# A change to a kernel

A Trainium2 kernel in raw Bass. Each change is traced through the code before it is run; then its result is given, and at the end why.

## The inputs

From the reference program:

~~~python
D_MODEL = 1024
BATCH = 1
SEQ = 256
DEPTH = 2
PLE_DIM = 256
D_FF = 2816
LN_EPS = 1e-5
DEEPNORM_ALPHA = (2 * DEPTH) ** 0.25
DEEPNORM_BETA = (8 * DEPTH) ** -0.25
MACARON_W = 0.5
RW_HEADS = 8
RW_HEAD = 64
RW_WIDTH = RW_HEADS * RW_HEAD
RW_DECAY_LORA = 64
RW_AAA_LORA = 64
RW_GATE_LORA = 160
RW_GN_EPS = 1e-5 * RW_HEAD
GLA_HEADS = 4
GLA_DK = 64
GLA_DV = 128
GLA_GATE_LORA = 16
GLA_GATE_NORM = 16.0
GLA_CHUNK = 64
GDN_HEADS = 4
GDN_DK = 128
GDN_DV = 128
GDN_CONV = 4
GDN_CHUNK = 64
HEAD_NORM_EPS = 1e-6
L2_EPS = 1e-6
N_BRANCH = 3
BRANCH_WIDTH = 512
RW_SPLITS = (RW_WIDTH, RW_WIDTH, RW_WIDTH, RW_DECAY_LORA, RW_AAA_LORA, RW_GATE_LORA)
GLA_SPLITS = (GLA_HEADS * GLA_DK, GLA_HEADS * GLA_DK, GLA_HEADS * GLA_DV, GLA_GATE_LORA, GLA_HEADS * GLA_DV)
GDN_QKV = GDN_HEADS * (2 * GDN_DK + GDN_DV)
GDN_SPLITS = (GDN_QKV, GDN_HEADS, GDN_HEADS, GDN_HEADS * GDN_DV)
RW_IN = sum(RW_SPLITS)
D_IN = sum(GROUP_SPLITS)
GRID_W = 64
CTX_LEN = 256
N_MIXERS = 2
def setup_inputs(seed=0):
    out = dict(first_inputs(seed))
    for name, value in second_inputs(seed + 1).items():
        if name != "x":
            out[name + "_2"] = value
    return out
def setup_inputs(seed=0):
    import zlib
    import numpy as np
    out = dict(_drawn_inputs(seed))
    spreads = {}
    factors = {'rw_w2': 8.0,
     'rw_a0': 8.0,
     'rw_a2': 3.638,
     'rw_k_k': 8.0,
     'rw_k_a': 8.0,
     'rw_r_k': 3.361,
     'rw_gn_g': 8.0,
     'rw_gn_b': 8.0,
     'gla_gk_w2': 8.0,
     'gla_norm_g': 8.0,
     'gdn_a_log': 3.57,
     'gdn_norm_g': 8.0,
     'ctx_2': 2.802,
     'norm_mix_w_2': 3.761,
     'attn_q_norm_2': 8.0,
     'attn_k_norm_2': 8.0,
     'hgrn_out_norm_2': 6.819,
     'norm_ffn_w_2': 3.311}
    for name, (base, spread) in spreads.items():
        noise = np.random.default_rng([zlib.crc32(name.encode()), seed]).standard_normal(out[name].shape)
        drawn = base * np.exp(spread * noise) if base else spread * noise
        out[name] = jnp.asarray(drawn.astype(out[name].dtype))
    for name, factor in factors.items():
        out[name] = (out[name] * factor).astype(out[name].dtype)
    return out
~~~

## The kernel

This version passes the check below. Parts that the changes do not touch are left out, as marked.

~~~python
from contextlib import ExitStack
import numpy as np
import concourse.bass as bass
from concourse import mybir
F32 = mybir.dt.float32
U32 = mybir.dt.uint32
ACT = mybir.ActivationFunctionType
ALU = mybir.AluOpType
AX = mybir.AxisListType
P = 128
D = 1024
KT = D // P
SEQ = 256
# ... lines 14 to 21 left out
RING = 3
# ... lines 23 to 31 left out
        self.wait_ge, self.sem_inc = eng.wait_ge, eng.sem_inc
    def up(self, sem, n=1):
        self.raised[sem.name] = self.raised.get(sem.name, 0) + n
        return n
    def sent(self, sem):
        return self.raised[sem.name]
    def due(self, sem, n=1):
        self.seen[sem.name] = self.seen.get(sem.name, 0) + n
        return self.seen[sem.name]
class Banks:
    def __init__(self, banks, filled, freed):
        self.banks, self.filled, self.freed = banks, filled, freed
        self.opened = self.taken = 0
    def next_free(self):
        return self.opened + 1
    def free_bank(self):
        self.opened += 1
        return self.banks[(self.opened - 1) % len(self.banks)]
    def next_filled(self):
        return self.taken + 1
    def filled_bank(self):
        self.taken += 1
        return self.banks[(self.taken - 1) % len(self.banks)]
def constants():
# ... lines 56 to 74 left out
    for name, m in parts.items():
        at[name] = (n, m.shape[1])
        cols.append(m.astype(np.float32))
# ... lines 78 to 82 left out
def two_blocks(nc, a, out):
    ctx = ExitStack()
    with ctx:
        def sb(name, shape, dt=F32):
            return ctx.enter_context(nc.sbuf_tensor(name, shape, dt))
        def sem(name):
            return ctx.enter_context(nc.semaphore(name))
        L_ready = sem("L_ready")
        PT_ready = sem("PT_ready")
# ... lines 92 to 94 left out
        act_step = sem("act_step")
# ... lines 96 to 132 left out
        dve_step = sem("dve_step")
# ... lines 134 to 172 left out
        max_ready = sem("max_ready")
# ... lines 174 to 179 left out
        p_T_ready = sem("p_T_ready")
        p_landed = sem("p_landed")
        ple_ready = sem("ple_ready")
# ... lines 183 to 188 stand in the diff
        qk_std_ready = sem("qk_std_ready")
        qk_tile_ready = sem("qk_tile_ready")
        qk_tile_turned = sem("qk_tile_turned")
# ... lines 192 to 230 left out
        products_kept = sem("products_kept")
        quarter_silu = sem("quarter_silu")
        x_sums = sem("x_sums")
# ... lines 234 to 240 stand in the diff
        xtok = sb("xtok", [P, 2, D])
        ctok = sb("ctok", [P, 2, D])
        xT = sb("xT", [P, KT, 512])
# ... lines 244 to 267 left out
        arena = sb("arena", [P, arena_cols])
# ... lines 269 to 279 left out
        block = ctx.enter_context(nc.Block())
# ... lines 281 to 288 left out
        def sp_program(eng):
            sp = Side(eng)
            blocks = [0]
            def load(*parts):
                n = blocks[0]
                eng.wait_ge(block_used, sp.due(block_used))
                for k0, c0, src in parts:
                    kk, w = src.shape[1], src.shape[2]
                    if k0 is None:
                        dst = ring[:, n % RING].rearrange("p k n -> p (k n)")[:, 0:kk * w].rearrange(
                            "p (k n) -> p k n", n=w)
                    else:
                        dst = ring[:, n % RING, k0:k0 + kk, c0:c0 + w]
                    eng.dma_start(dst, src).then_inc(block_landed[n % RING], 16)
                blocks[0] += 1
                block_parts.append(len(parts))
            def ffn(w_gate, g0, w_up, u0, w_down, modulation=None, marks=(), streams=1):
                mine = []
                ffn_blocks.append(mine)
                for b in range(FT // 2):
                    mine.append(blocks[0])
# ... lines 310 to 312 left out
                for half in range(2 * streams):
                    for k0 in range(0, FT, 8):
                        mine.append(blocks[0])
                        load((0, 0, k_rows(w_down, 512 * (half % 2), 512)[:, k0:min(k0 + 8, FT)]))
# ... lines 317 to 360 left out
        class Tensor(Side):
# ... lines 362 to 366 left out
            def mm(self, o, lhsT, rhs, start=True, stop=True):
                return self.e.matmul(o, lhsT, rhs, start=start, stop=stop, skip_group_check=True)
            def turn(self, o, x, n=P):
                return self.e.transpose(o, x, ident[0:n, 0:n])
# ... lines 371 to 388 left out
        def pe_turn_x(pe, tts, banks):
            for tt, src in tts:
                pe.wait_ge(x_ready, pe.due(x_ready))
                for q in range(2):
                    pe.wait_ge(banks[q].freed, banks[q].next_free())
                    bank = banks[q].free_bank()
                    for k in range(4):
                        kt = 4 * q + k
                        mm = pe.turn(bank[:, k * P:(k + 1) * P], src[:, kt * P:(kt + 1) * P])
                        if k == 3:
                            mm.then_inc(banks[q].filled, 1)
        def pe_T(pe, blk, banks, c0, widths, T=SEQ, x=None):
            x = xT if x is None else x
            per = 512 // T
            for g in range(0, len(widths), per):
                pe.wait_ge(banks.freed, banks.next_free())
                bank = banks.free_bank()
                mine = widths[g:g + per]
                for j, w in enumerate(mine):
                    for k in range(KT):
# ... lines 409 to 412 left out
                        if j == len(mine) - 1 and k == KT - 1:
                            mm.then_inc(banks.filled, 1)
                    c0 += w
        def pe_tok(pe, blk, banks, c0, w, lhs, tts=(0, 1), K=KT, start=True, last=True, opened=None):
            if opened is None:
                opened = []
                for _ in tts:
                    pe.wait_ge(banks.freed, banks.next_free())
                    opened.append(banks.free_bank())
            for tt, bank in zip(tts, opened):
                for k in range(K):
# ... lines 424 to 426 left out
                    if last and k == K - 1:
                        mm.then_inc(banks.filled, 1)
# ... lines 429 to 485 left out
        def pe_ffn7(pe, between, in_down=None):
# ... lines 487 to 529 left out
            for half in range(2 * w.streams):
                s, h = half // 2, 2 * passes_before(f) + half
                banks = psum[0:4] if half % 2 else psum[4:8]
# ... lines 533 to 570 left out
        def act_ffn7(act, between, in_down=None, between_streams=None):
# ... lines 572 to 595 left out
            for half in range(2 * w.streams):
# ... lines 597 to 601 left out
                banks = psum[0:4] if half % 2 else psum[4:8]
                act.wait_ge(down_products, 7 * h + 1)
                act.wait_ge(down_read, h)
                e.copy(w.kept[:, 0], banks[0][:, 0:256]).then_inc(down_kept, act.up(down_kept))
                act.wait_ge(down_kept, act.sent(down_kept))
                act.wait_ge(down_products, 7 * h + 4)
                e.copy(w.kept[:, 1], banks[3][:, 0:256]).then_inc(down_kept, act.up(down_kept))
# ... lines 609 to 635 left out
        def dve_ffn7(dve, apply, early_rows=None, in_down=None):
# ... lines 637 to 685 left out
            for half in range(2 * w.streams):
# ... lines 687 to 689 left out
                banks = psum[0:4] if half % 2 else psum[4:8]
# ... lines 691 to 705 left out
                def add(out_, a_, b_, done=dve_step):
                    v.tensor_tensor(out_, a_, b_, ALU.add).then_inc(done, dve.up(done))
                    dve.wait_ge(done, dve.sent(done))
# ... lines 709 to 740 left out
        def dve_residual_norm(dve, scale, gated=None, early=None):
# ... lines 742 to 775 left out
        def dve_normalize(dve, x, tt):
# ... lines 777 to 783 left out
            v.reciprocal(small[:, 4:5], small[:, 3:4]).then_inc(dve_step, dve.up(dve_step))
# ... lines 785 to 802 left out
        def dve_layer_norm(dve, l, n, scale, gated=None, early=None):
# ... lines 804 to 828 left out
        def act_ln_turn(act, l, n, tt, qs, between=None):
            for q in qs:
                act.wait_ge(to_act.filled, to_act.next_filled())
                bank = to_act.filled_bank()
                for k in range(4):
                    g, b = ln_gb(l, n, 4 * q + k)
                    ins = act.e.activation(xT[:, 4 * q + k, tt * P:(tt + 1) * P], bank[:, k * P:(k + 1) * P], ACT.Identity,
                                           scale=g, bias=b)
                    done = to_act.freed if k == 3 else act_step
                    ins.then_inc(done, act.up(done))
                    act.wait_ge(done, act.sent(done))
# ... lines 840 to 845 left out
        def dve_ln_turn(dve, l, n, tt, q):
            dve.wait_ge(to_dve.filled, to_dve.next_filled())
            bank = to_dve.filled_bank()
            for k in range(4):
# ... lines 850 to 852 left out
                done = to_dve.freed if k == 3 else dve_step
                ins.then_inc(done, dve.up(done))
                dve.wait_ge(done, dve.sent(done))
# ... lines 856 to 1068 left out
        def act_gate(act, half, tt, first=None, last=None):
# ... lines 1070 to 1083 left out
        def pe_branch(pe, between=None, turn_last=False):
            def turn(tt):
                pe.wait_ge(branch_ready, pe.due(branch_ready))
                pe.wait_ge(to_dve.freed, to_dve.next_free())
                bank = to_dve.free_bank()
                for k in range(4):
                    mm = pe.turn(bank[:, k * P:(k + 1) * P], br_tok[:, tt, k * P:(k + 1) * P])
                    if k == 3:
                        mm.then_inc(to_dve.filled, 1)
# ... lines 1093 to 1188 left out
        def act_mix(act, l):
# ... lines 1190 to 1201 left out
            for tt in range(2):
                act.wait_ge(to_act.filled, to_act.next_filled())
                bank = to_act.filled_bank()
                act.e.copy(gla_v[:, tt], bank[:]).then_inc(to_act.freed, act.up(to_act.freed))
# ... lines 1206 to 1213 left out
            act.e.copy(gla_lo[0:16, :], bank[0:16, 0:SEQ]).then_inc(to_act.freed, act.up(to_act.freed))
            act.wait_ge(to_act.freed, act.sent(to_act.freed))
            act.sem_inc(gla_in_ready, act.up(gla_in_ready))
            for tt in range(2):
                act.wait_ge(to_act.filled, to_act.next_filled())
                bank = to_act.filled_bank()
                act.e.copy(gdn_ab[:, tt], bank[:, 0:8]).then_inc(to_act.freed, act.up(to_act.freed))
# ... lines 1221 to 1241 left out
        def act_rwkv_inputs(act):
# ... lines 1243 to 1250 left out
            for dst, col, ready in ((sw, W0, sw_ready), (bT, A0, a_ready)):
                for pair in range(2):
                    act.wait_ge(to_act.filled, to_act.next_filled())
                    bank = to_act.filled_bank()
                    for j in range(2):
                        hp = 2 * pair + j
                        ins = act.e.activation(dst[:, hp], bank[:, j * SEQ:(j + 1) * SEQ], ACT.Sigmoid,
                                               bias=cols[:, col + hp:col + hp + 1])
# ... lines 1259 to 1265 left out
            for tt in range(2):
                act.wait_ge(to_act.filled, to_act.next_filled())
                bank = to_act.filled_bank()
                act.e.copy(g_tok[:, tt], bank[:]).then_inc(to_act.freed, act.up(to_act.freed))
                act.wait_ge(to_act.freed, act.sent(to_act.freed))
            act.sem_inc(g_ready, act.up(g_ready))
        def act_rwkv_exps(act):
            act.wait_ge(L_ready, act.due(L_ready))
            act.e.activation(eiL[:], eL[:], ACT.Exp, scale=RWK_C).then_inc(act_step, act.up(act_step))
            act.wait_ge(act_step, act.sent(act_step))
            act.e.activation(eL[:], eL[:], ACT.Exp, scale=-RWK_C).then_inc(act_step, act.up(act_step))
            act.wait_ge(act_step, act.sent(act_step))
            act.e.activation(eLx[:], eLx[:], ACT.Exp, scale=-RWK_C).then_inc(expL_ready, act.up(expL_ready))
# ... lines 1279 to 1519 left out
        def dve_solve(dve, AT, Tm, Um, Am):
# ... lines 1521 to 1532 left out
            for l in range(1, len(LEVELS)):
                for b in range(2):
# ... lines 1535 to 1537 left out
                    X = Tm[:, 4 * b:4 * b + 4]
# ... lines 1539 to 1541 left out
                    X = Um[:, 4 * b:4 * b + 4]
# ... lines 1543 to 1554 left out
        CHUNKS = (slice(0, C), slice(C, 2 * C))
# ... lines 1556 to 1590 left out
        def pe_rwkv(pe):
# ... lines 1592 to 1616 left out
            for tt in range(2):
# ... lines 1618 to 1652 left out
                for c in range(2):
# ... lines 1654 to 1658 left out
                    for h in range(8):
                        hp, par = h // 2, h % 2
# ... lines 1661 to 1677 left out
                    for h in range(8):
                        hp, par = h // 2, h % 2
# ... lines 1680 to 1685 left out
                    if (tt, c) != (1, 1):
                        pe.wait_ge(to_dve.freed, to_dve.next_free())
                        bank = to_dve.free_bank()
                        for h in range(8):
                            hp, par = h // 2, h % 2
# ... lines 1691 to 1716 left out
        def act_gla(act):
# ... lines 1718 to 1724 left out
            act.e.activation(gtmp, gtmp, ACT.Exp, scale=-1.0).then_inc(act_step, act.up(act_step))
            act.wait_ge(act_step, act.sent(act_step))
            act.e.activation(gtmp, gtmp, ACT.Ln, bias=1.0).then_inc(gk_log_ready, act.up(gk_log_ready))
            act.wait_ge(gk_log_ready, act.sent(gk_log_ready))
            act.wait_ge(gb_ready, act.due(gb_ready))
            act.e.activation(gE, gb, ACT.Exp, scale=1.0 / 16).then_inc(act_step, act.up(act_step))
            act.wait_ge(act_step, act.sent(act_step))
            act.e.activation(gkend, gkend, ACT.Exp, scale=1.0 / 16).then_inc(gE_ready, act.up(gE_ready))
# ... lines 1733 to 1737 left out
            for l, h in enumerate(LEVELS):
                fq, fk = halves(gF, h, True)
                act.wait_ge(diff_ready, act.due(diff_ready))
                act.e.activation(fq, fq, ACT.Exp, scale=1.0 / 16).then_inc(act_step, act.up(act_step))
                act.wait_ge(act_step, act.sent(act_step))
                act.e.activation(fk, fk, ACT.Exp, scale=-1.0 / 16).then_inc(decay_ready, act.up(decay_ready))
# ... lines 1744 to 1747 left out
        def dve_gla(dve):
# ... lines 1749 to 1778 left out
            for par in range(2):
                r_ = slice(64 * par, 64 * par + 64)
                v.tensor_tensor(gQb[r_, par], q[r_], gE[r_], ALU.mult).then_inc(dve_step, dve.up(dve_step))
# ... lines 1782 to 1803 left out
            for l, h in enumerate(LEVELS):
                dve.wait_ge(decay_ready, dve.due(decay_ready))
                for i, (dst, src) in enumerate(((gQ, q), (gkF, k))):
                    ins = v.tensor_tensor(halves(dst, h, True)[i], halves(src, h, True)[i], halves(gF, h, True)[i],
                                          ALU.mult)
                    done = level_ready if i else dve_step
                    ins.then_inc(done, dve.up(done))
                    dve.wait_ge(done, dve.sent(done))
# ... lines 1812 to 1860 left out
        def pe_gla(pe):
# ... lines 1862 to 1903 left out
            for tt in range(2):
                for c in range(2):
# ... lines 1906 to 1909 left out
                    for h in range(4):
                        hp, par = h // 2, h % 2
# ... lines 1912 to 1921 left out
                    for h in range(4):
                        hp, par = h // 2, h % 2
# ... lines 1924 to 1953 left out
        def act_gdn(act):
            e = act.e
            act.wait_ge(softplus_in_ready, act.due(softplus_in_ready))
            e.copy(dspread[0:8], ident[0:8, 0:8].unsqueeze(2).broadcast_to([8, 8, P])).then_inc(act_step, act.up(act_step))
            act.wait_ge(act_step, act.sent(act_step))
            e.activation(ea_s, ab_par[:, 0], ACT.Exp).then_inc(act_step, act.up(act_step))
            act.wait_ge(act_step, act.sent(act_step))
            e.activation(sp_s, sp_s, ACT.Exp, scale=-1.0).then_inc(act_step, act.up(act_step))
            act.wait_ge(act_step, act.sent(act_step))
            e.activation(sp_s, sp_s, ACT.Ln, bias=1.0).then_inc(softplus_log_ready, act.up(softplus_log_ready))
# ... lines 1964 to 1971 left out
            e.activation(ddec[:], ddec[:], ACT.Exp).then_inc(act_step, act.up(act_step))
            act.wait_ge(act_step, act.sent(act_step))
            e.activation(eG_s, G_s, ACT.Exp).then_inc(act_step, act.up(act_step))
            act.wait_ge(act_step, act.sent(act_step))
            e.activation(kend_s, kend_s, ACT.Exp).then_inc(act_step, act.up(act_step))
            act.wait_ge(act_step, act.sent(act_step))
            e.activation(eend_s, eend_s, ACT.Exp).then_inc(ddecay_ready, act.up(ddecay_ready))
# ... lines 1979 to 1995 left out
        def dve_conv(dve):
            v = nc.vector
            for t in range(12):
# ... lines 1999 to 2009 left out
                for s in (1, 2, 3):
                    ins = v.scalar_tensor_tensor(out=y[:, s:], in0=x[:, 0:SEQ - s], scalar=tap(3 - s), in1=y[:, s:],
                                                 op0=ALU.mult, op1=ALU.add)
                    done = conv_ready if s == 3 else dve_step
                    ins.then_inc(done, dve.up(done))
                    dve.wait_ge(done, dve.sent(done))
# ... lines 2016 to 2022 left out
        def dve_gdn(dve):
# ... lines 2024 to 2070 left out
            v.reciprocal(dss[0:8], dss[0:8]).then_inc(dnorm_inverse_ready, dve.up(dnorm_inverse_ready))
# ... lines 2072 to 2332 left out
        def act_ple_keep(act, dst, f, half, tt):
            act.wait_ge(to_act.filled, to_act.next_filled())
            bank = to_act.filled_bank()
            act.e.activation(dst[:, half, tt], bank[:], f).then_inc(to_act.freed, act.up(to_act.freed))
# ... lines 2337 to 2395 left out
        def pe_ada_turn(pe):
# ... lines 2397 to 2399 left out
            pe.turn(bank[:, 0:P], ada_rows[:, pe.ada % 2]).then_inc(to_act.filled, 1)
# ... lines 2401 to 2408 left out
        def act_ada_product(act, home=False):
            act.wait_ge(to_act.filled, to_act.next_filled())
            bank = to_act.filled_bank()
            act.e.copy(ada_rows[:, act.ada_rows % 2], bank[:, 0:P]).then_inc(to_act.freed, act.up(to_act.freed))
# ... lines 2413 to 2437 left out
        def act_turn_c(act):
# ... lines 2439 to 2449 left out
            act.e.copy(ln_cols, bank[:, 0:P]).then_inc(to_act.freed, act.up(to_act.freed))
# ... lines 2451 to 2481 left out
        def act_norm_evict(act, l, which, streams):
            for s in streams:
                for q in range(4):
                    act.wait_ge(to_act.filled, to_act.next_filled())
                    bank = to_act.filled_bank()
                    for j in range(2):
                        kt = 2 * q + j
                        sh = mod[:, l, (SH1, SH2)[which] * KT + kt, s:s + 1]
                        ins = act.e.activation(xT[:, kt, s * SEQ:(s + 1) * SEQ], bank[:, j * SEQ:(j + 1) * SEQ],
                                               ACT.Identity, scale=Amod[:, l, which, kt, s:s + 1], bias=sh)
# ... lines 2492 to 2498 left out
        def dve_rstd(dve, tt):
# ... lines 2500 to 2510 left out
            v.reciprocal(small[:, 4:5], small[:, 3:4]).then_inc(dve_step, dve.up(dve_step))
            dve.wait_ge(dve_step, dve.sent(dve_step))
        def dve_norm_tile(dve, s, tt, homes=None):
# ... lines 2514 to 2530 left out
        def dve_gate_diagonals(dve, l, which, streams, diag):
            for i, (s, q) in enumerate(gate_groups(streams)):
                k0 = which * KT + 4 * q
                ins = nc.vector.tensor_tensor(
                    diag[:, i].rearrange("p (k n) -> p k n", k=4), ident.unsqueeze(1).broadcast_to([P, 4, P]),
                    mod[:, l, k0:k0 + 4, s:s + 1].broadcast_to([P, 4, P]), ALU.mult)
# ... lines 2537 to 2548 left out
        def act_gate_rows(act, streams):
            for s, q in gate_groups(streams):
                act.wait_ge(to_act.filled, to_act.next_filled())
                bank = to_act.filled_bank()
                ins = act.e.copy(lnp[:, s, q * 512:(q + 1) * 512], bank[:])
# ... lines 2554 to 2556 left out
        def ffn_gated_residual(dve, tmp, norm=None):
            v = nc.vector
            def apply(s, half, tt, y, complete):
                if s == half == tt == 0:
                    dve.wait_ge(gate_rows_ready, dve.due(gate_rows_ready))
                c_ = slice(half * 512, (half + 1) * 512)
# ... lines 2563 to 2574 left out
        def pe_gate_rows(pe, streams, diag, banks=to_dve):
            for i in range(2 * len(streams)):
                pe.wait_ge(diag_ready, pe.due(diag_ready))
                pe.wait_ge(banks.freed, banks.next_free())
                bank = banks.free_bank()
                mm = pe.mm(bank[:], ones, diag[:, i])
                mm.then_inc(banks.filled, 1)
        def dve_gated_tile(dve, s, tt, half, tmp):
            v = nc.vector
            c_ = slice(half * 512, (half + 1) * 512)
# ... lines 2585 to 2605 left out
        gtmp7 = at(F_END + 2048 + 1536, 512)
        t = Bump(0)
        QKH = 20
# ... lines 2609 to 2620 stand in the diff
        am = at(t.o + QKH * 64 + P, 64)
        adiag = at(t.o + QKH * 64 + P + 64, 4, 512)
        QKV_ORDER = (2, 3, 0, 1)
        def pe_attention(pe):
            pe.wait_ge(xT_ready, pe.due(xT_ready))
            blks = []
            for n in range(5):
                for b in range(3 if n < 4 else 0):
                    if n == 0:
                        blks.append(pe.block())
                    pe_tok(pe, blks[b], to_act, 0, 512 if b < 2 else 256, x_lhs, (QKV_ORDER[n],))
# ... lines 2632 to 2635 left out
                    pe_norm_mod(pe, (0,))
                    continue
                if n == 1:
# ... lines 2639 to 2646 stand in the diff
                            o = (4 * q + k) * P
                            mm = pe.turn(bank[:, k * P:(k + 1) * P], src[:, o:o + P])
                            if k == 0:
# ... lines 2650 to 2652 left out
                if n == 3:
                    for tt in range(4):
                        pe_tok(pe, blks[2], to_act, 256, 256, x_lhs, (tt,))
# ... lines 2656 to 2723 stand in the diff
                if n < 4:
                    tt = QKV_ORDER[n]
                    for half in range(2):
                        act.wait_ge(to_act.filled, to_act.next_filled())
                        bank = to_act.filled_bank()
                        ins = e.copy(qk_tok[:, tt, half * 512:(half + 1) * 512], bank[:])
# ... lines 2730 to 2733 left out
                    e.copy(qk_tok[:, tt, 1024:1280], bank[:, 0:256]).then_inc(to_act.freed, act.up(to_act.freed))
                    act.wait_ge(to_act.freed, act.sent(to_act.freed))
                    act.sem_inc(qkv_ready, act.up(qkv_ready))
                if n == 0:
# ... lines 2738 to 2745 stand in the diff
                                         bank[:].rearrange("p (k t) -> p k t", k=4))
                            ins.then_inc(to_act.freed, act.up(to_act.freed))
                            act.wait_ge(to_act.freed, act.sent(to_act.freed))
                    act.sem_inc(qk_tile_turned, act.up(qk_tile_turned))
                if n < 4:
                    act.wait_ge(qk_var_ready, act.due(qk_var_ready))
                    e.activation(am[:, 0:20], am[:, 0:20], ACT.Sqrt).then_inc(qk_std_ready, act.up(qk_std_ready))
                    act.wait_ge(qk_std_ready, act.sent(qk_std_ready))
                if n == 3:
                    for tt in range(4):
                        act.wait_ge(to_act.filled, to_act.next_filled())
                        bank = to_act.filled_bank()
                        e.copy(av_tok[:, tt], bank[:, 0:256]).then_inc(to_act.freed, act.up(to_act.freed))
                        act.wait_ge(to_act.freed, act.sent(to_act.freed))
# ... lines 2760 to 2812 stand in the diff
                dve.wait_ge(qkv_ready, dve.due(qkv_ready))
                x = qk_tok[:, tt].rearrange("p (h n) -> p h n", n=64)
# ... lines 2815 to 2817 left out
                v.tensor_reduce(am[:, 0:20], sq3, AX.X, ALU.add).then_inc(dve_step, dve.up(dve_step))
                dve.wait_ge(dve_step, dve.sent(dve_step))
                ins = v.tensor_scalar(am[:, 0:20], am[:, 0:20], 1.0 / 64, 1e-6, ALU.mult, ALU.add)
# ... lines 2821 to 2823 left out
                v.reciprocal(am[:, 20:40], am[:, 0:20]).then_inc(dve_step, dve.up(dve_step))
                dve.wait_ge(dve_step, dve.sent(dve_step))
                ins = v.tensor_tensor(x, x, am[:, 20:40].unsqueeze(2).broadcast_to([P, QKH, 64]), ALU.mult)
# ... lines 2827 to 2834 left out
                if tt < 2:
                    x5 = qk_tok[:, tt].rearrange("p (h x e n) -> p h x e n", x=2, e=2, n=16)
                    x1, x2 = x5[:, :, :, 0], x5[:, :, :, 1]
                    n = QKH * 32
                    def table(i):
                        o = (2 * tt + i) * 32
                        return rope[:, o:o + 32].rearrange("p (x n) -> p x n", x=2).unsqueeze(1).broadcast_to([P, QKH, 2, 16])
# ... lines 2842 to 2853 left out
                    dve.wait_ge(dve_step, dve.sent(dve_step))
                    v.tensor_tensor(x2, tmp(2), tmp(3), ALU.add).then_inc(dve_step, dve.up(dve_step))
# ... lines 2856 to 2926 stand in the diff
        hz = [u(2, KT, SEQ), u(2, KT, SEQ)]
        hq = u(KT * SEQ)
# ... lines 2929 to 2966 left out
        def pe_hgrn(pe):
# ... lines 2968 to 2983 left out
            def first_state(back, values):
# ... lines 2985 to 2988 left out
                for b in range(2):
                    pe.wait_ge(to_dve.freed, to_dve.next_free())
                    bank = to_dve.free_bank()
                    for j in range(4):
                        s_ = slice((4 * b + j) * P, (4 * b + j + 1) * P)
# ... lines 2994 to 3016 left out
            for l in range(1 + len(LEVELS)):
                late_unit(l)
                pe.wait_ge(level_ready, pe.due(level_ready))
                for tt in range(2):
                    pe.wait_ge(to_dve.freed, to_dve.next_free())
                    bank = to_dve.free_bank()
                    for h in range(KT):
                        for c, r_ in enumerate(CHUNKS):
# ... lines 3025 to 3032 left out
            def inside_chunks(tt):
                for b in range(2):
                    pe.wait_ge(to_act.freed, to_act.next_free())
                    bank = to_act.free_bank()
                    readout[tt].append(bank)
                    for j in range(4):
                        h = 4 * b + j
                        for r_ in CHUNKS:
# ... lines 3041 to 3103 left out
        def act_hgrn(act):
            e = act.e
            def evict(dst, f=None):
                act.wait_ge(to_act.filled, to_act.next_filled())
                bank = to_act.filled_bank()
                src = bank[:] if len(dst.shape) == 2 else bank[:].rearrange("p (a t) -> p a t", a=2)
# ... lines 3110 to 3122 left out
            def ctx_decay():
                act.wait_ge(ctx_diff_ready, act.due(ctx_diff_ready))
                e.activation(hQ, hQ, ACT.Exp).then_inc(ctx_decay_ready, act.up(ctx_decay_ready))
# ... lines 3126 to 3157 left out
            def decay(back, h, q_half, diff, ready):
                q_part, k_part = halves(hF[back], h, not back)
                act.wait_ge(diff, ready)
                e.activation(q_part, q_part, ACT.Exp).then_inc(act_step, act.up(act_step))
                act.wait_ge(act_step, act.sent(act_step))
                e.activation(k_part, k_part, ACT.Exp, scale=-1.0).then_inc(decay_ready, act.up(decay_ready))
# ... lines 3164 to 3169 left out
            for back in range(2):
                act.wait_ge(gb_ready, act.due(gb_ready))
                e.activation(hkend[back], hkend[back], ACT.Exp).then_inc(gE_ready, act.up(gE_ready))
                act.wait_ge(gE_ready, act.sent(gE_ready))
            for back in range(2):
                e.activation(hF[back], hb[back], ACT.Exp).then_inc(gE_ready, act.up(gE_ready))
# ... lines 3176 to 3217 left out
        def dve_hgrn(dve):
# ... lines 3219 to 3224 left out
            def step(ins, done=dve_step):
                ins.then_inc(done, dve.up(done))
                dve.wait_ge(done, dve.sent(done))
# ... lines 3228 to 3370 left out
        def act_parameters(act):
# ... lines 3372 to 3374 left out
            act.e.copy(cols[:], bank[:, 0:P]).then_inc(act_step, act.up(act_step))
            act.wait_ge(act_step, act.sent(act_step))
            act.e.copy(lbc[:, 0:16], bank[:, P:P + 16]).then_inc(to_act.freed, act.up(to_act.freed))
# ... lines 3378 to 3380 left out
            act.e.activation(lbc[:, 0:16], lbc[:, 0:16], ACT.Exp).then_inc(lb_exp_ready, act.up(lb_exp_ready))
# ... lines 3382 to 3404 left out
        def dve_parameters(dve):
# ... lines 3406 to 3429 left out
            v.reciprocal(m_, m_).then_inc(dve_step, dve.up(dve_step))
# ... lines 3431 to 3616 left out
~~~

## The check

Each version is built for the chip and then run in the instruction-level simulator with its race detector on. The run must end, and the outputs must be finite and agree with the reference within bounds. A version can fail by a data race, a semaphore race, a deadlock, NaN or inf, wrong values, a read of memory that it has not written, or a refusal by the build. The simulator fills memory that was never written with NaN and refuses most reads of bytes that still belong to an earlier tile.

## Change 1, to the kernel above

~~~diff
--- before.py
+++ after.py
@@ -183,6 +183,11 @@
         pool_step = sem("pool_step")
         probs_ready = sem("probs_ready")
         probs_scaled = sem("probs_scaled")
+        probs_turned = sem("probs_turned")
+        scores_read = sem("scores_read")
+        scores_ready = sem("scores_ready")
+        values_kept = sem("values_kept")
+        values_weighed = sem("values_weighed")
         qkT_ready = sem("qkT_ready")
         qk_norm_landed = sem("qk_norm_landed")
         qk_ready = sem("qk_ready")
@@ -234,7 +239,8 @@
         xT_dve_ready = sem("xT_dve_ready")
         xn_ready = sem("xn_ready")
         block_landed = [sem(f"block_landed{i}") for i in range(RING)]
-        psum = [ctx.enter_context(nc.psum_tensor(f"bank{i}", [P, 512], F32)) for i in range(8)]
+        bank_all = ctx.enter_context(nc.psum_tensor("bank", [P, 8, 512], F32))
+        psum = [bank_all[:, i] for i in range(8)]
         to_dve = Banks(psum[:4], dve_bank_filled, dve_bank_freed)
         to_act = Banks(psum[4:], act_bank_filled, act_bank_freed)
         ring = sb("ring", [P, RING, 8, 512])
@@ -2609,12 +2615,12 @@
         oT = t(8, 512)
         qk_tok = t(4, QKH * 64)
         av_tok = t(4, 256)
-        kz = t(8, P)
-        kTz = t(8, 512)
+        kk = t(4, P)
+        kT = t(4, 512)
         qT = oT
         Pb = t(2, 2, 512)
         t(2, 4, SEQ)
-        PT = qk_tok[:].rearrange("p a n -> p (a n)")[:, 0:4 * 4 * SEQ].rearrange("p (u k t) -> p u k t", u=4, k=4)
+        PT = qk_tok[:].rearrange("p a n -> p (a n)")[:, 0:4 * 4 * SEQ].rearrange("p (u r n) -> p u r n", u=4, r=2)
         asq = at(t.o, QKH * 64)
         rope_t = Pb[:].rearrange("p a b c -> p (a b c)")
         qkn = at(t.o + QKH * 64, 2, 64)
@@ -2639,8 +2645,8 @@
                     pe_gate_rows(pe, (0, 1), adiag)
                     pe.wait_ge(xT_ready, pe.due(xT_ready))
                 pe.wait_ge(qk_tile_ready, pe.due(qk_tile_ready))
-                for src in (qk_tok[:, QKV_ORDER[n - 1]], kz[:].rearrange("p a b -> p (a b)")):
-                    for q in range(2):
+                for src, nq in ((qk_tok[:, QKV_ORDER[n - 1]], 2), (kk[:].rearrange("p a b -> p (a b)"), 1)):
+                    for q in range(nq):
                         pe.wait_ge(to_act.freed, to_act.next_free())
                         bank = to_act.free_bank()
                         for k in range(4):
@@ -2656,68 +2662,67 @@
                     pe.used()
             pe.wait_ge(qkT_ready, pe.due(qkT_ready))
             units = attention_units()
-            score_banks.clear()
+            pe.wait_ge(to_act.freed, to_act.next_free() + 3)
+            pe.wait_ge(to_dve.freed, to_dve.next_free() + 3)
             def scores(u):
-                h, s = units[u]
-                kvp = 2 * (h // 4) + h % 2
-                if s == 0:
-                    for qt in range(2):
-                        pe.wait_ge(to_act.freed, to_act.next_free())
-                        bank = to_act.free_bank()
-                        score_banks.append((to_act.opened, bank))
-                        mm = pe.mm(bank[:], qT[:, h // 2, qt * P:(qt + 1) * P], kTz[:, kvp])
-                        mm.then_inc(to_act.filled, 1)
-                else:
-                    pe.wait_ge(to_act.freed, to_act.next_free())
-                    bank = to_act.free_bank()
-                    score_banks.append((to_act.opened, bank))
-                    for qt in range(2):
-                        mm = pe.mm(bank[:, qt * SEQ:(qt + 1) * SEQ], qT[:, h // 2, SEQ + qt * P:SEQ + (qt + 1) * P],
-                                   kTz[:, kvp, SEQ:512])
-                        if qt:
-                            mm.then_inc(to_act.filled, 1)
+                i, s, qt = units[u]
+                if u >= 2:
+                    pe.wait_ge(scores_read, u - 1)
+                for q in (qt,) if s == 0 else range(2):
+                    for par, r_ in enumerate(CHUNKS):
+                        bank = score_pair(u)[:, par]
+                        o = bank if s == 0 else bank[:, q * SEQ:(q + 1) * SEQ]
+                        mm = pe.mm(o, qT[r_, i, s * SEQ + q * P:s * SEQ + (q + 1) * P], kT[r_, i // 2, s * SEQ:512])
+                mm.then_inc(scores_ready, 1)
             def turn_probs(u):
-                h, s = units[u]
-                pe.wait_ge(probs_scaled, pe.due(probs_scaled))
-                nk = 4 if s == 0 else 2
-                for k0 in range(0, nk, 2):
-                    pe.wait_ge(to_act.freed, to_act.next_free())
-                    bank = to_act.free_bank()
-                    for k in range(k0, k0 + 2):
-                        for qt in range(2):
-                            o = (k - k0) * SEQ + qt * P
-                            src = Pb[:, u % 2, qt, k * P:(k + 1) * P] if s == 0 else \
-                                Pb[:, u % 2, 0, qt * SEQ + k * P:qt * SEQ + (k + 1) * P]
-                            mm = pe.turn(bank[:, o:o + P], src)
-                            if k > k0 and qt:
-                                mm.then_inc(to_act.filled, 1)
-            def weigh_pair(u):
-                h, s = units[u]
-                pe.wait_ge(PT_ready, pe.due(PT_ready, 2))
-                nk = 4 if s == 0 else 2
-                pe.wait_ge(to_dve.freed, to_dve.next_free())
-                bank = to_dve.free_bank()
+                i, s, qt = units[u]
+                pe.wait_ge(probs_scaled, u + 1)
+                if u:
+                    pe.wait_ge(PT_ready, 2 * u)
+                for par in range(2):
+                    for k in range(4):
+                        o = k * P if s == 0 else k % 2 * SEQ + k // 2 * P
+                        mm = pe.turn(turn_pair[:, par, k * P:(k + 1) * P], Pb[:, u % 2, par, o:o + P])
+                    mm.then_inc(probs_turned, 1)
+            def weigh(u):
+                i, s, qt = units[u]
+                n = 8 * s + i
+                bank = psum[n % 2]
+                pe.wait_ge(PT_ready, 2 * u + 2)
+                if n >= 2 and qt == 0:
+                    pe.wait_ge(values_kept, n - 1)
+                g_ = slice(i // 2 * 64, (i // 2 + 1) * 64)
+                nk, w = (4, P) if s == 0 else (2, SEQ)
                 for k in range(nk):
-                    tt = k if s == 0 else 2 + k
-                    for par in range(2):
-                        mm = pe.mm(bank[64 * par:64 * par + 64, 0:SEQ], av_tok[:, tt, (h // 4) * 64:(h // 4 + 1) * 64],
-                                   PT[:, (u + par) % 4, k], k == 0, k == nk - 1)
-                mm.then_inc(to_dve.filled, 1)
-            for u in range(len(units) + 2):
+                    for par, r_ in enumerate(CHUNKS):
+                        mm = pe.mm(bank[r_, qt * P:qt * P + w], av_tok[:, 2 * s + k, g_], PT[:, u % 4, par, k * w:(k + 1) * w],
+                                   k == 0, k == nk - 1)
+                if s or qt:
+                    mm.then_inc(values_weighed, 1)
+            for u in range(len(units) + 3):
                 if u < len(units):
                     scores(u)
-                if 1 <= u <= len(units):
-                    turn_probs(u - 1)
-                if u >= 3 and u % 2:
-                    weigh_pair(u - 3)
+                if 2 <= u < len(units) + 2:
+                    turn_probs(u - 2)
+                if u >= 3:
+                    weigh(u - 3)
             pe.wait_ge(oT_ready, pe.due(oT_ready))
             for half in range(2):
                 blk = pe.block()
                 pe_tok(pe, blk, to_dve, 0, 512, lambda k, tt: oT[:, k, tt * P:(tt + 1) * P], (0, 1, 2, 3))
                 pe.used()
-        score_banks = []
         def attention_units():
-            return [(h, s) for s in range(2) for h in range(16)]
+            return [(i, 0, qt) for i in range(8) for qt in range(2)] + [(i, 1, 0) for i in range(8)]
+        def score_pair(u):
+            return bank_all[:, 4 + 2 * (u % 2):6 + 2 * (u % 2)]
+        turn_pair = bank_all[:, 2:4]
+        def by_query(u, x):
+            n = 2 if units_stream(u) == 0 else 4
+            return x[:, 4 * (u % 2):4 * (u % 2) + n]
+        def units_stream(u):
+            return int(u >= 16)
+        def probs(u, j):
+            return Pb[:, u % 2, j] if units_stream(u) == 0 else Pb[:, u % 2, j // 2, j % 2 * SEQ:(j % 2 + 1) * SEQ]
         def act_attention(act):
             e = act.e
             for n in range(5):
@@ -2738,8 +2743,8 @@
                     act_norm_evict(act, 0, 0, (0,))
                 else:
                     t0 = QKV_ORDER[n - 1] * P
-                    for dst in (qT, kTz):
-                        for q in range(2):
+                    for dst, nq in ((qT, 2), (kT, 1)):
+                        for q in range(nq):
                             act.wait_ge(to_act.filled, to_act.next_filled())
                             bank = to_act.filled_bank()
                             ins = e.copy(dst[:, 4 * q:4 * q + 4, t0:t0 + P],
@@ -2760,53 +2765,34 @@
             act.sem_inc(qkT_ready, act.up(qkT_ready))
             units = attention_units()
             def exps(u):
-                h, s = units[u]
-                if s:
-                    act.wait_ge(max_ready, act.due(max_ready))
-                if s == 0:
-                    for qt in range(2):
-                        act.wait_ge(max_ready, act.due(max_ready))
-                        act.wait_ge(to_act.filled, to_act.next_filled())
-                        bank = to_act.filled_bank()
-                        ins = e.activation(Pb[:, u % 2, qt], bank[:], ACT.Exp, scale=0.125,
-                                           bias=am[:, 4 * (u % 2) + 2 + qt:4 * (u % 2) + 3 + qt],
-                                           accum_out=am[:, 8 + 2 * (u % 2) + qt:9 + 2 * (u % 2) + qt])
-                        ins.then_inc(to_act.freed, act.up(to_act.freed))
-                        act.wait_ge(to_act.freed, act.sent(to_act.freed))
-                        act.sem_inc(probs_ready, act.up(probs_ready))
-                else:
-                    act.wait_ge(to_act.filled, to_act.next_filled())
-                    bank = to_act.filled_bank()
-                    for qt in range(2):
-                        ins = e.activation(Pb[:, u % 2, 0, qt * SEQ:(qt + 1) * SEQ], bank[:, qt * SEQ:(qt + 1) * SEQ],
-                                           ACT.Exp, scale=0.125,
-                                           bias=am[:, 4 * (u % 2) + 2 + qt:4 * (u % 2) + 3 + qt],
-                                           accum_out=am[:, 8 + 2 * (u % 2) + qt:9 + 2 * (u % 2) + qt])
-                        if qt:
-                            ins.then_inc(to_act.freed, act.up(to_act.freed))
-                            act.wait_ge(to_act.freed, act.sent(to_act.freed))
-                        else:
-                            ins.then_inc(act_step, act.up(act_step))
-                            act.wait_ge(act_step, act.sent(act_step))
-                    act.sem_inc(probs_ready, act.up(probs_ready))
+                i, s, qt = units[u]
+                act.wait_ge(scores_ready, u + 1)
+                act.wait_ge(max_ready, act.due(max_ready))
+                bias, total = by_query(u, am[:, 0:8]), by_query(u, am[:, 8:16])
+                for j in range(2 if s == 0 else 4):
+                    src = score_pair(u)[:, j] if s == 0 else score_pair(u)[:, j // 2, j % 2 * SEQ:(j % 2 + 1) * SEQ]
+                    ins = e.activation(probs(u, j), src, ACT.Exp, scale=0.125, bias=bias[:, j:j + 1],
+                                       accum_out=total[:, j:j + 1])
+                    if j < (1 if s == 0 else 3):
+                        ins.then_inc(act_step, act.up(act_step))
+                        act.wait_ge(act_step, act.sent(act_step))
+                ins.then_inc(scores_read, act.up(scores_read))
+                act.wait_ge(scores_read, act.sent(scores_read))
+                act.sem_inc(probs_ready, act.up(probs_ready))
             def keep_PT(u):
-                h, s = units[u]
-                for k0 in range(0, 4 if s == 0 else 2, 2):
-                    act.wait_ge(to_act.filled, to_act.next_filled())
-                    bank = to_act.filled_bank()
-                    ins = e.copy(PT[:, u % 4, k0:k0 + 2], bank[:].rearrange("p (k t) -> p k t", k=2))
-                    ins.then_inc(to_act.freed, act.up(to_act.freed))
-                    act.wait_ge(to_act.freed, act.sent(to_act.freed))
-                act.sem_inc(PT_ready, act.up(PT_ready))
-            for u in range(len(units) + 1):
+                for par in range(2 if units[u][1] == 0 else 1):
+                    act.wait_ge(probs_turned, 2 * u + par + 1)
+                    ins = e.copy(PT[:, u % 4, par], turn_pair[:, par])
+                    ins.then_inc(act_step, act.up(act_step))
+                    act.wait_ge(act_step, act.sent(act_step))
+                    act.sem_inc(PT_ready, act.up(PT_ready))
+            for u in range(len(units) + 2):
+                if u >= 2:
+                    keep_PT(u - 2)
                 if u < len(units):
                     exps(u)
-                if u >= 1:
-                    keep_PT(u - 1)
         def dve_attention(dve):
             v = nc.vector
-            v.memset(kz[:], 0.0).then_inc(dve_step, dve.up(dve_step))
-            dve.wait_ge(dve_step, dve.sent(dve_step))
             dve_gate_diagonals(dve, 0, GT1, (0, 1), adiag)
             dve.wait_ge(qk_norm_landed, dve.due(qk_norm_landed, 32))
             for tt in QKV_ORDER:
@@ -2856,71 +2842,60 @@
                     dve.wait_ge(dve_step, dve.sent(dve_step))
                 if tt != QKV_ORDER[0]:
                     dve.wait_ge(qk_tile_turned, dve.due(qk_tile_turned))
-                kzv = kz[:].rearrange("p (g r) n -> p g r n", r=2)
-                for par in range(2):
-                    ins = v.tensor_copy(kzv[:, :, par, 64 * par:64 * par + 64], x[:, 16:20])
-                    ins.then_inc(dve_step, dve.up(dve_step))
-                    dve.wait_ge(dve_step, dve.sent(dve_step))
+                ins = v.tensor_copy(kk[:].rearrange("p g (r n) -> p g r n", r=2),
+                                    x[:, 16:20].unsqueeze(2).broadcast_to([P, 4, 2, 64]))
+                ins.then_inc(dve_step, dve.up(dve_step))
+                dve.wait_ge(dve_step, dve.sent(dve_step))
                 dve.sem_inc(qk_tile_ready, dve.up(qk_tile_ready))
                 if tt == QKV_ORDER[0]:
                     dve_keep_gate_rows(dve, (0, 1))
             dve.wait_ge(qk_tile_turned, dve.due(qk_tile_turned))
             units = attention_units()
-            banks = list(score_banks)
             def maxes(u):
-                h, s = units[u]
-                o = 4 * (u % 2)
-                if s == 0:
-                    for qt in range(2):
-                        n, bank = banks.pop(0)
-                        dve.wait_ge(to_act.filled, n)
-                        ins = v.tensor_reduce(am[:, o + qt:o + qt + 1], bank[:], AX.X, ALU.max)
+                dve.wait_ge(scores_ready, u + 1)
+                src = score_pair(u)
+                if units[u][1]:
+                    src = src.rearrange("p r (q n) -> p r q n", q=2)
+                ins = v.tensor_reduce(by_query(u, am[:, 16:24]), src, AX.X, ALU.max)
+                ins.then_inc(dve_step, dve.up(dve_step))
+                dve.wait_ge(dve_step, dve.sent(dve_step))
+                ins = v.tensor_scalar(by_query(u, am[:, 0:8]), by_query(u, am[:, 16:24]), -0.125, None, ALU.mult)
+                ins.then_inc(max_ready, dve.up(max_ready))
+                dve.wait_ge(max_ready, dve.sent(max_ready))
+            def scale(u):
+                r = by_query(u, am[:, 24:32])
+                dve.wait_ge(probs_ready, dve.due(probs_ready))
+                v.reciprocal(r, by_query(u, am[:, 8:16])).then_inc(dve_step, dve.up(dve_step))
+                dve.wait_ge(dve_step, dve.sent(dve_step))
+                n = 2 if units[u][1] == 0 else 4
+                for j in range(n):
+                    ins = v.tensor_scalar(probs(u, j), probs(u, j), r[:, j:j + 1], None, ALU.mult)
+                    if j < n - 1:
                         ins.then_inc(dve_step, dve.up(dve_step))
-                        dve.wait_ge(dve_step, dve.sent(dve_step))
-                        ins = v.tensor_scalar(am[:, o + 2 + qt:o + 3 + qt], am[:, o + qt:o + qt + 1], -0.125, None, ALU.mult)
-                        ins.then_inc(max_ready, dve.up(max_ready))
-                        dve.wait_ge(max_ready, dve.sent(max_ready))
-                else:
-                    n, bank = banks.pop(0)
-                    dve.wait_ge(to_act.filled, n)
-                    ins = v.tensor_reduce(am[:, o:o + 2], bank[:].rearrange("p (a b) -> p a b", a=2), AX.X, ALU.max)
-                    ins.then_inc(dve_step, dve.up(dve_step))
-                    dve.wait_ge(dve_step, dve.sent(dve_step))
-                    ins = v.tensor_scalar(am[:, o + 2:o + 4], am[:, o:o + 2], -0.125, None, ALU.mult)
-                    ins.then_inc(max_ready, dve.up(max_ready))
-                    dve.wait_ge(max_ready, dve.sent(max_ready))
-            def scale(u):
-                h, s = units[u]
-                o = 2 * (u % 2)
-                r = am[:, 12 + o:14 + o]
-                for qt in range(2):
-                    if s == 0 or qt == 0:
-                        dve.wait_ge(probs_ready, dve.due(probs_ready))
-                        part = slice(qt, qt + 1) if s == 0 else slice(0, 2)
-                        v.reciprocal(r[:, part], am[:, 8 + o:10 + o][:, part]).then_inc(dve_step, dve.up(dve_step))
-                        dve.wait_ge(dve_step, dve.sent(dve_step))
-                    pv = Pb[:, u % 2, qt] if s == 0 else Pb[:, u % 2, 0, qt * SEQ:(qt + 1) * SEQ]
-                    ins = v.tensor_scalar(pv, pv, r[:, qt:qt + 1], None, ALU.mult)
-                    if qt:
-                        ins.then_inc(probs_scaled, dve.up(probs_scaled))
-                        dve.wait_ge(probs_scaled, dve.sent(probs_scaled))
-                    else:
-                        ins.then_inc(dve_step, dve.up(dve_step))
-                        dve.wait_ge(dve_step, dve.sent(dve_step))
-            def keep_o(u):
-                h, s = units[u]
-                dve.wait_ge(to_dve.filled, to_dve.next_filled())
-                bank = to_dve.filled_bank()
-                ins = v.tensor_copy(oT[:, h // 2, s * SEQ:(s + 1) * SEQ], bank[:, 0:SEQ])
-                ins.then_inc(to_dve.freed, dve.up(to_dve.freed))
-                dve.wait_ge(to_dve.freed, dve.sent(to_dve.freed))
-            for u in range(len(units) + 3):
+                dve.wait_ge(dve_step, dve.sent(dve_step))
+                ins.then_inc(probs_scaled, dve.up(probs_scaled))
+                dve.wait_ge(probs_scaled, dve.sent(probs_scaled))
+            def keep_PT(u):
+                dve.wait_ge(probs_turned, 2 * u + 2)
+                v.tensor_copy(PT[:, u % 4, 1], turn_pair[:, 1]).then_inc(dve_step, dve.up(dve_step))
+                dve.wait_ge(dve_step, dve.sent(dve_step))
+                dve.sem_inc(PT_ready, dve.up(PT_ready))
+            def keep_o(n):
+                dve.wait_ge(values_weighed, n + 1)
+                ins = v.tensor_copy(oT[:, n % 8, n // 8 * SEQ:(n // 8 + 1) * SEQ], psum[n % 2][:, 0:SEQ])
+                ins.then_inc(values_kept, dve.up(values_kept))
+                dve.wait_ge(values_kept, dve.sent(values_kept))
+            for u in range(len(units) + 4):
                 if u < len(units):
                     maxes(u)
-                if u >= 4 and u % 2 == 0:
-                    keep_o(u - 4)
-                if u < len(units):
-                    scale(u)
+                if 1 <= u <= len(units):
+                    scale(u - 1)
+                if u >= 2 and u - 2 < len(units) and units[u - 2][1]:
+                    keep_PT(u - 2)
+                if u >= 4:
+                    i, s, qt = units[u - 4]
+                    if s or qt:
+                        keep_o(8 * s + i)
             dve.sem_inc(oT_ready, dve.up(oT_ready))
             dve_gated_residual(dve, (0, 1), gtmp_row, lambda: dve_T(dve, dve.ffns, 0))
         u = Bump(0)
~~~

### Trace

1. Hunks in order.
- Five semaphores are added.
- The eight PSUM tensors become one `bank_all` [P, 8, 512], with `psum` as its slices.
- `kz`/`kTz` become `kk` (4,P) and `kT` (4,512), and `PT` becomes (u, r, n) = (4, 2, 512) over `qk_tok`.
- The PE key turn takes one bank instead of two.
- PE `scores`, `turn_probs` and `weigh` use fixed banks: scores 4-7, turns 2-3, values 0-1.
- Helpers `attention_units`, `score_pair`, `probs` and `by_query` are added or changed.
- ACT evicts one `kT` bank, and `exps` and `keep_PT` are rewritten.
- DVE loses the `kz` memset, and `kk`, `maxes`, `scale`, `keep_PT` and `keep_o` are new.

2. `psum[i]` is `bank_all[:, i]`: 512 fp32, 2 KiB, one bank. Eight of them fill 16 KiB, the PSUM size that the Trainium skill's PSUM page gives. Later `bank[:]` and column slices keep shape [P, 512].

3. Is `kk` written in full? The copy takes `x[:, 16:20]`, broadcast to [P, 4, 2, 64], which covers 4x128 columns. The memset was needed only for padding. PE turns `nq` = 2 then 1 banks; ACT evicts 2 then 1. `kT[:, 0:4, t0:t0+P]` is filled for four token tiles. The attention's layout in the arena shrinks by 512 + 2048 columns; what else lives near the moved `am` and `adiag` is left out.

4. Does the entry to fixed banks wait for every rotating bank? `next_free()` is opened+1 and the first opening needs 1, so four starting credits fit four banks. `next_free() + 3` = opened+4 then means all are freed. The seeding is left out. On exit PE has waited for `oT_ready` and PT_ready 48, so banks 0-3 are quiet. These bank handovers hold.

5. Score shapes. Unit 0 is (0,0,0): `qT[0:64, 0, 0:128]` with `kT[0:64, 0, 0:512]` goes to bank 4, and rows 64-127 to bank 5. Unit 17 is (1,1,0): q=0 and q=1 fill halves of banks 6 and 7 with keys 256:512. The skill's PSUM page warns about different row tiles writing one bank; here each row tile keeps its own bank. Nothing accumulates in these banks, so the second start costs nothing.

6. Transposed order. For s=1, `o = k % 2 * SEQ + k // 2 * P` gives sources 0, 256, 128, 384 for k=0..3. Destination `k * P` is then key tile 0 with both query tiles, then key tile 1. `weigh` reads `PT[:, u % 4, par, k * 256:(k + 1) * 256]` with `av_tok[:, 2 + k]`. For s=0 it reads 128 columns with `av_tok[:, k]`. Both match, and i//2 equals the old h//4.

7. Value banks. Outputs for par 0 and 1 lie on different quadrants, so each `k == 0` start clears only its own bits; qt=1 starts after qt=0 is complete. Bank n%2 waits for `values_kept` n-1, which covers output n-2. `keep_o` overwrites `oT[:, i, ...]`, which is `qT`, only after both query tiles were scored. No early overwrite.

8. Score bank reuse. `scores(u)` waits for `scores_read` u-1, met by the last exp of unit u-2. That exp followed `max_ready`, which follows the DVE reduce. Both readers of banks 4-7 are covered.

9. `PT_ready` has two incrementers in stream 1. Can one engine supply the other's count? For unit 16, ACT adds one and DVE adds one, from 32 to 34. PE waits only at 34, and turns of unit 17 wait for 34, so neither engine can begin its unit 17 increment. The wait needs both, so it is unambiguous.

10. Progress. PE iteration 2 does scores(2) with `scores_read` 1, then turn(0) with `probs_scaled` 1; DVE iteration 1 gives scale(0). ACT iteration 2 keeps unit 0 and then runs exps(2). Last: PE iteration 26 weighs unit 23 and DVE iteration 27 keeps n=15. Unit 18 (n=10) needs `values_kept` 9, given in DVE iteration 20, before PE iteration 21. No cycle.

11. `am` slots. exps(u+1) writes totals in the slot that scale(u-1) read. It waits for max_ready of u+1, which DVE raises one iteration after scale(u-1). That closes the statistics.

12. Who holds `Pb[:, u % 2]` between the PE turn of u-2 and the exp of u? In stream 0, ACT's `keep_PT(u - 2)` loops over both par and reaches `act.wait_ge(probs_turned, 2 * u + par + 1)` with par=1. For exps(2) that is 2, so all of unit 0's turns are complete.

13. In stream 1 the loop is `range(2 if units[u][1] == 0 else 1)`. ACT iteration 18 runs keep_PT(16), waits for `probs_turned` 33 only, copies bank 2, then runs exps(18). Count 33 is raised after the four turns of par 0. The four turns of par 1 read `Pb[:, 0, 1, ...]` and raise 34. exps(18) at j=2 and j=3 writes `probs(18, 2)` and `probs(18, 3)`, which are `Pb[:, 0, 1, 0:256]` and `Pb[:, 0, 1, 256:512]`: the same bytes.

14. Does another wait of exps(18) cover it? `scores_ready` 19 comes from scores(18), which PE issues before turn_probs(16) in iteration 18. `max_ready` for 18 comes from DVE iteration 18's first call, before that iteration's keep_PT(16), the only holder of the wait for 34; the newest turn DVE has seen is unit 15's. The `act_step` waits are ACT's own. Nothing orders the par 1 reads before these writes. The same holds for units 19 to 23.

15. The chain is a write after read across PE and ACT on SBUF. ACT's copy and two exps will usually give PE time to finish, so values may well be right, but time is not an order. Forecast: the missing order is present on every schedule from unit 18 on, and the race detector should report it; no earlier fault appeared in steps 2 to 11.

Verdict before the run: it fails with a data race (chance of passing: 6 in 100).

### Result

The version failed with a data race.

~~~text
RaceCondition: Single-core race (core 0)
WRITE(arena) without proper synchronization with prior op READ(arena) which is PE instruction #8489, but this WRITE is only synchronized with PE instructions through #8488.
Prior Instruction I-10749 :  PE Matmult out=[dt.float32@bank_set+1536:[[4096, 128], [1, 128]]] in=[dt.float32@cst_set:[[1745, 128], [1, 128]], dt.float32@arena_set+13312:[[26944, 128], [1, 128]]] start_tensor_calc=True stop_tensor_calc=True is_transpose=True tile_size=(128, 128) tile_position=(0, 0) 
Current Instruction I-16756 : ACT Activation wait:S[act_step]>=216 out=[dt.float32@arena_set+13312:[[26944, 128], [1, 256]], dt.float32@arena_set+18314:[[26944, 128], [1, 1]]] in=[dt.float32@bank_set+2560:[[4096, 128], [1, 256]], dt.float32@arena_set+18306:[[26944, 128], [1, 1]], 0.125, 0] func=ActivationFunctionType.Exp  update:S[act_step]++1
~~~

## Trying a fix

Step 13 found it. ACT I-16756 is `exps(18)` at j=2, reading bank 5 (2560) and writing `Pb[:, 0, 1]` (13312). PE I-10749, #8489, turns those bytes to bank 3 (1536); #8488 ends par 0. ACT needs `probs_turned` 2u+2, also for the last units.

~~~diff
--- before.py
+++ after.py
@@ -2787,4 +2787,5 @@
                     act.wait_ge(act_step, act.sent(act_step))
                     act.sem_inc(PT_ready, act.up(PT_ready))
+                act.wait_ge(probs_turned, 2 * u + 2)
             for u in range(len(units) + 2):
                 if u >= 2:
~~~

For unit 16 ACT now waits for 34 before `exps(18)`, so all eight turns have read `Pb`. PE's par 1 turns need only `probs_scaled` 17 and `PT_ready` 32, both already due without `exps(18)`, so no cycle arises. In stream 0 the added wait repeats one already passed. The remaining risk is a hidden fault in units 18 to 23 or in the left-out code that follows; the recounted bank and statistics handovers show none. Chance of passing: 89 in 100.

The patched version passed the check.

The run confirms that the wait for `probs_turned` 2u+2 orders the overwrite and that no further fault shows; it was not run on a chip. The patch cures the fault and keeps the change whole. It orders slightly more than the bytes need: `exps(18)` at j=0 and j=1 writes only par 0's bytes, yet now also waits for the par 1 turns. "also for the last units" is a guess: after units 22 and 23 no exp follows in the printed code, so any need there rests on left-out lines.

## Why change 1 failed

The rule comes from the message: a write needs an order after an earlier read of the same bytes. Before the change ACT evicted every turn bank itself, through `to_act.filled`, before it reused `Pb`. On a chip the order is missing too: the Trainium skill's overview says that engines synchronise only through semaphores. Corrupted probabilities are possible there; whether timing hides it was not run.

The trace in hindsight. Steps 13 and 14 decided it: they follow the par 1 turns and exclude every other wait of `exps(18)`. Step 12 names what protected stream 0, ACT's own par 1 pass of the copy loop, which the second stream skips. Step 4 rests partly on the seeding of the banks, and step 3 on the arena neighbours, both left out. The patched version keeps the fixed banks, the split `PT_ready` increments and the statistics slots, so the simulator bears out steps 4, 9 and 11.

To carry over. When a change hands half of a buffer's copy-out to another engine, check that each later overwrite of the source is still ordered after the last read of the bytes that it writes, by a wait of its own or through another engine, and not only for the half that the overwriting engine copies itself.
